# A change to a kernel

A Trainium2 kernel in Tile for eight cores. Each change is traced through the code before it is run; then its result is given, and at the end why.

## The inputs

From the reference program:

~~~python
D_MODEL = 1024
BATCH = 1
SEQ = 2048
DEPTH = 1
HEAD_DIM = 64
A_Q_HEADS = 8
A_KV_HEADS = 2
A_GROUP = A_Q_HEADS // A_KV_HEADS
B_HEADS = 4
B_V_DIM = 2 * HEAD_DIM
A_Q = A_Q_HEADS * HEAD_DIM
A_KV = A_KV_HEADS * HEAD_DIM
B_QK = B_HEADS * 2 * HEAD_DIM
B_V = B_HEADS * B_V_DIM
MIX_WIDTH = A_Q + B_V
IN_WIDTH = A_Q + 2 * A_KV + 2 * B_QK + B_V
D_FF = 4 * D_MODEL
GRID_W = 64
ROPE_THETA = 10000.0
REL_BUCKETS = 32
REL_MAX_DIST = 128
Q_BLOCK = 128
EPS = 1e-6
kernel_name = "hymba_style_gqa_diffattn_encoder_layer"
_drawn_inputs = setup_float32
def setup_float32(seed: int = 0) -> dict:
    key = jax.random.key(0)
    ks = jax.random.split(key, 20)
    f32 = jnp.float32
    nrm = lambda k, shape, s: jax.random.normal(k, shape, f32) * s
    return {
        "x": nrm(ks[0], (BATCH, SEQ, D_MODEL), 1.0),
        "attn_norm_g": 1.0 + nrm(ks[1], (DEPTH, D_MODEL), 0.05),
        "w_in": nrm(ks[2], (DEPTH, D_MODEL, IN_WIDTH), D_MODEL ** -0.5),
        "a_q_norm_g": 1.0 + nrm(ks[3], (DEPTH, HEAD_DIM), 0.05),
        "a_k_norm_g": 1.0 + nrm(ks[4], (DEPTH, HEAD_DIM), 0.05),
        "b_q_norm_g": 1.0 + nrm(ks[5], (DEPTH, HEAD_DIM), 0.05),
        "b_k_norm_g": 1.0 + nrm(ks[6], (DEPTH, HEAD_DIM), 0.05),
        "lambda_q1": nrm(ks[7], (DEPTH, HEAD_DIM), 0.1),
        "lambda_k1": nrm(ks[8], (DEPTH, HEAD_DIM), 0.1),
        "lambda_q2": nrm(ks[9], (DEPTH, HEAD_DIM), 0.1),
        "lambda_k2": nrm(ks[10], (DEPTH, HEAD_DIM), 0.1),
        "b_subln_g": 1.0 + nrm(ks[11], (DEPTH, B_V_DIM), 0.05),
        "rel_bias": nrm(ks[12], (REL_BUCKETS, B_HEADS), 0.5),
        "w_out": nrm(ks[13], (DEPTH, MIX_WIDTH, D_MODEL), MIX_WIDTH ** -0.5),
        "mlp_norm_g": 1.0 + nrm(ks[14], (DEPTH, D_MODEL), 0.05),
        "w_up": nrm(ks[15], (DEPTH, D_MODEL, D_FF), D_MODEL ** -0.5),
        "w_down": nrm(ks[16], (DEPTH, D_FF, D_MODEL), D_FF ** -0.5),
    }
def setup_float32(seed=0):
    import zlib
    import numpy as np
    out = dict(_drawn_inputs(seed))
    spreads = {}
    factors = {'a_q_norm_g': 8.0,
     'a_k_norm_g': 8.0,
     'lambda_k1': 23.44,
     'lambda_q2': 31.866,
     'lambda_k2': 53.156,
     'lambda_q1': 8.0}
    for name, (base, spread) in spreads.items():
        noise = np.random.default_rng([zlib.crc32(name.encode()), seed]).standard_normal(out[name].shape)
        drawn = base * np.exp(spread * noise) if base else spread * noise
        out[name] = __import__('jax').numpy.asarray(drawn.astype(out[name].dtype))
    for name, factor in factors.items():
        out[name] = (out[name] * factor).astype(out[name].dtype)
    return out
def setup_inputs():
    return {k: jnp.asarray(v).astype(jnp.bfloat16) for k, v in setup_float32(0).items()}
~~~

## The kernel

This version passes the check below. Parts that the changes do not touch are left out, as marked.

~~~python
import math
from contextlib import ExitStack
import numpy as np
import ml_dtypes
import concourse.bass as bass
from concourse import mybir
F32 = mybir.dt.float32
BF = mybir.dt.bfloat16
FH = mybir.dt.float16
ACT = mybir.ActivationFunctionType
ALU = mybir.AluOpType
AX = mybir.AxisListType
EPS = 1e-6
LAMBDA_INIT = 0.8 - 0.6 * math.exp(0.0)
GROUPS = [list(range(8))]
LAG = 3
def input_shard_spec():
    return {"x": (None, ("core_a", "core_b", "hbm"), None)}
def _rope_tables():
    half = 32
    inv = (1.0 / (np.float32(10000.0) ** (np.arange(0, half, 2, dtype=np.float32) / np.float32(half)))).astype(np.float32)
    pos = np.arange(2048)
    ar = (pos // 64).astype(np.float32)[:, None] * inv[None, :]
    ac = (pos % 64).astype(np.float32)[:, None] * inv[None, :]
    cr, sr, cc, sc = np.cos(ar), np.sin(ar), np.cos(ac), np.sin(ac)
    c = np.concatenate([cr, cr, cc, cc], axis=1)
    s = np.concatenate([-sr, sr, -sc, sc], axis=1)
    return np.concatenate([c, s], axis=1).astype(np.float32)
def _bucket(rel):
    n = np.abs(rel)
    edges = np.array([12, 16, 23, 32, 46, 64, 91])
    large = 8 + (n[..., None] >= edges).sum(-1)
    return (rel > 0) * 16 + np.where(n < 8, n, np.minimum(large, 15))
# ... lines 34 to 49 left out
def _far_tables():
    t = np.zeros((8, 32, 2304), np.float32)
    for r in range(8):
        t[r, _bucket(np.arange(2304) - 256 * r - 255), np.arange(2304)] = 1.0
    return t.reshape(256, 2304).astype(ml_dtypes.bfloat16)
def _consts():
    c = np.zeros((128, 256), np.float32)
    c[:, 0:128] = np.eye(128)
    c[:, 128:256] = np.eye(128)[::-1]
    return c.astype(ml_dtypes.bfloat16)
def kernel(tc, ins, outs):
    nc = tc.nc
    out = outs[0]
    E_ = mybir.EngineType
    PE = E_.PE
# ... lines 65 to 71 left out
    wf_d = nc.dram_tensor("bias_line_all", [4, 2304], BF)
# ... lines 73 to 75 left out
    w_d = nc.dram_tensor("bias_line", [4, 1024], FH)
    es = ExitStack()
    P0 = es.enter_context(tc.sbuf_pool(name="P0", bufs=1))
    Ws = ExitStack()
    W = Ws.enter_context(tc.sbuf_pool(name="W", bufs=1, side="right"))
    KVs = ExitStack()
    KV = KVs.enter_context(tc.sbuf_pool(name="KV", bufs=1))
    INs = ExitStack()
    IN = INs.enter_context(tc.sbuf_pool(name="IN", bufs=1, side="right"))
    TM = INs.enter_context(tc.sbuf_pool(name="TM", bufs=1, side="right"))
    PS = es.enter_context(tc.psum_pool(name="PS", bufs=3))
    def b2(name, dt=F32):
        return PS.tile([128, 2, 512] if dt == F32 else [128, 2, 1024], dt, name=name, tag="b2")
    def po(name, dt=F32):
        return PS.tile([128, 2, 512] if dt == F32 else [128, 2, 1024], dt, name=name, tag="o", bufs=1)
    warm = P0.tile([128, 1], F32, name="warm")
    nc.vector.memset(warm[:], 1.0)
    wz = P0.tile([128, 512], BF, name="wz")
    nc.vector.memset(wz[:], 0.0)
    wps = b2("ps_warm")
    def warm_pe(n):
        for _ in range(n):
            nc.tensor.matmul(wps[:, 0, 0:96], lhsT=wz[:, 0:128], rhs=wz[:, 0:96], start=True, stop=True)
    qaug = KV.tile([128, 8, 256], FH, name="qaug")
    kaug = KV.tile([128, 2, 8, 256], FH, name="kaug")
    nc.vector.memset(kaug[64:128], 0.0)
    nc.vector.memset(qaug[64:128], 0.0)
    x_sb = P0.tile([128, 2, 1024], BF, name="x_sb")
    xv = ins["x"][0].rearrange("(t p) d -> p t d", p=128)
    w_in = ins["w_in"][0].rearrange("(c p) n -> p c n", p=128)
    cons = P0.tile([128, 256], BF, name="cons")
    gT = IN.tile([16, 128], BF, name="gT")
    w_kva = IN.tile([128, 8, 256], BF, name="w_kva")
    w_qa = IN.tile([128, 8, 512], BF, name="w_qa")
    w_kb = IN.tile([128, 8, 512], BF, name="w_kb")
    w_vb = IN.tile([128, 8, 512], BF, name="w_vb")
    w_qb = IN.tile([128, 8, 512], BF, name="w_qb")
    rope = IN.tile([128, 2, 128], F32, name="rope")
    oneh = IN.tile([32, 1032], BF, name="oneh")
    gb = KV.tile([128, 2, 64], BF, name="gb")
    g2 = KV.tile([128, 2], BF, name="g2")
    lamv = KV.tile([128, 4, 64], BF, name="lamv")
    subg = KV.tile([128, 128], BF, name="subg")
    rb = KV.tile([32, 4], BF, name="rb")
    rbs = KV.tile([32, 4], BF, name="rbs")
    pro = ExitStack()
    two = ExitStack()
    two.enter_context(tc.manual_schedule(engines={E_.Pool, E_.PE}))
    pro.enter_context(tc.manual_schedule(engines={E_.SP, E_.Activation, E_.DVE}))
    warm_pe(74)
    nc.sync.dma_start(out=x_sb[:, 0, :], in_=xv[:, 0, :])
    nc.scalar.dma_start(out=x_sb[:, 1, :], in_=xv[:, 1, :])
    nc.gpsimd.dma_start(out=cons[:], in_=cons_d[:, :])
    nc.scalar.preload_act_table_set("natural_log_exp_and_others")
    nc.sync.dma_start(out=gT[0:8, :], in_=ins["attn_norm_g"][0].rearrange("(c p) -> c p", p=128))
    nc.sync.dma_start(out=gT[8:16, :], in_=ins["mlp_norm_g"][0].rearrange("(c p) -> c p", p=128))
    nc.sync.dma_start(out=w_kva[:], in_=w_in[:, :, 512:768])
    nc.gpsimd.dma_start(out=gb[:, 1, :], in_=ins["a_k_norm_g"][0].partition_broadcast(128))
    nc.gpsimd.dma_start(out=gb[:, 0, :], in_=ins["a_q_norm_g"][0].partition_broadcast(128))
    nc.gpsimd.dma_start(out=rb[:], in_=ins["rel_bias"][:, :])
    frow = IN.tile([128, 256], BF, name="frow")
    nc.gpsimd.dma_start(out=frow[:, 0:64], in_=ins["b_q_norm_g"][0].partition_broadcast(128))
    nc.gpsimd.dma_start(out=frow[:, 64:128], in_=ins["b_k_norm_g"][0].partition_broadcast(128))
    nc.gpsimd.dma_start(out=frow[:, 128:256], in_=ins["rel_bias"].rearrange("b h -> (b h)").partition_broadcast(128))
    pid_s = nc.sync.partition_id()
    nc.sync.dma_start(
        out=rope[:], in_=rope_d[bass.ds(pid_s * 256, 256), :].rearrange("(t p) c -> p t c", p=128)
    )
    nc.sync.dma_start(out=w_qa[:], in_=w_in[:, :, 0:512])
    nc.sync.dma_start(out=oneh[:], in_=oneh_d[bass.ds(pid_s * 32, 32), :])
    nc.sync.dma_start(out=w_kb[:], in_=w_in[:, :, 1280:1792])
    nc.sync.dma_start(out=w_vb[:], in_=w_in[:, :, 1792:2304])
    nc.sync.dma_start(out=w_qb[:], in_=w_in[:, :, 768:1280])
    ident = cons[:, 0:128]
    antih = P0.tile([128, 128], FH, name="antih")
    identh = P0.tile([128, 128], FH, name="identh")
    nc.vector.tensor_copy(out=identh[:], in_=ident)
    nc.vector.tensor_copy(out=antih[:], in_=cons[:, 128:256])
    onesc = P0.tile([128, 1], BF, name="onesc")
    nc.vector.memset(onesc[:], 1.0)
    recvA = KV.tile([128, 8, 516], FH, name="recvA")
    recvBt = KV.tile([128, 2, 8, 1028], BF, name="recvBt")
    recvB = [recvBt[:, i] for i in range(2)]
    sendA = IN.tile([128, 516], FH, name="sendA")
    sendB = [IN.tile([128, 1028], BF, name="sendB%d" % i) for i in range(2)]
# ... lines 161 to 165 left out
    qpair = KV.tile([128, 4, 256], FH, name="qpair")
    qbT = KV.tile([128, 4, 256], BF, name="qbT")
    mpad = KV.tile([128, 2, 66], BF, name="mpad")
    mhalf = KV.tile([128, 16], F32, name="mhalf")
    nc.gpsimd.memset(mhalf[:], -0.5)
    nc.gpsimd.memset(mpad[:], 0.0)
    epsc = P0.tile([128, 1], F32, name="epsc")
    nc.vector.memset(epsc[:], EPS)
    def rsqrt_act(ms, n, pool, tag):
        a = pool.tile([128, n], F32, name="rsa", tag=tag)
        nc.scalar.activation(out=a[:], in_=ms, func=ACT.Ln, bias=epsc[:])
        nc.scalar.activation(out=a[:], in_=a[:], func=ACT.Exp, scale=-0.5)
        return a
    gcol = P0.tile([128, 16], F32, name="gcol")
    xT = IN.tile([128, 8, 256], FH, name="xT")
    ssx = TM.tile([128, 2], F32, name="x_ss")
    rx = []
    for tb in range(2):
        junk = TM.tile([128, 1024], BF, name="x_sq%d" % tb, tag="x_sq")
# ... lines 185 to 189 left out
    for tb in range(2):
        dg = TM.tile([128, 128], FH, name="dg%d" % tb)
        nc.vector.tensor_scalar(out=dg[:], in0=ident, scalar1=rx[tb][:], scalar2=None, op0=ALU.mult)
        dgs.append(dg)
    for tb in range(2):
        ps = b2("ps_x%d" % tb)
        for c in range(8):
            nc.tensor.matmul(
                ps[:, c // 4, (c % 4) * 128:(c % 4 + 1) * 128], lhsT=x_sb[:, tb, c * 128:(c + 1) * 128], rhs=dgs[tb][:],
                start=True, stop=True,
            )
        if tb == 0:
            pg = po("pg", BF)
            nc.tensor.transpose(pg[:, 0, 0:16], gT[:], ident[0:16, 0:16])
            nc.vector.tensor_copy(out=gcol[:], in_=pg[:, 0, 0:16])
        warm_pe(8 + 12 * tb)
# ... lines 206 to 216 left out
    ropeq = IN.tile([128, 2, 2, 64], FH, name="ropeq")
    ropek = IN.tile([128, 2, 2, 64], FH, name="ropek")
    def fold_rope(tab, gi, scl):
        g = gb[:, gi, :]
        gs = IN.tile([128, 2, 64], F32, name="gs%d" % gi)
        nc.vector.tensor_scalar(out=gs[:, 0, :], in0=g, scalar1=scl, scalar2=None, op0=ALU.mult)
        gv = g.rearrange("p (a b c) -> p a b c", a=2, b=2)
        gw = gs[:, 1, :].rearrange("p (a b c) -> p a b c", a=2, b=2)
        nc.vector.tensor_scalar(out=gw[:, :, 0, :], in0=gv[:, :, 1, :], scalar1=scl, scalar2=None, op0=ALU.mult)
        nc.vector.tensor_scalar(out=gw[:, :, 1, :], in0=gv[:, :, 0, :], scalar1=scl, scalar2=None, op0=ALU.mult)
        nc.vector.tensor_tensor(
            out=tab[:], in0=rope[:].rearrange("p t (a d) -> p t a d", a=2),
            in1=gs[:].unsqueeze(1).to_broadcast([128, 2, 2, 64]), op=ALU.mult
        )
    fold_rope(ropek, 1, 1.0)
    fb = IN.tile([128, 192], F32, name="fb")
# ... lines 233 to 237 left out
    fm = IN.tile([128, 2], F32, name="fm")
    nc.vector.tensor_reduce(out=fm[:, 0:1], in_=fb[:, 0:64], axis=AX.X, op=ALU.max)
    nc.vector.tensor_reduce(out=fm[:, 1:2], in_=fb[:, 64:192], axis=AX.X, op=ALU.max)
    fi = P0.tile([1, 2], I32, name="fi")
    ff = KV.tile([128, 1], F32, name="ff")
    nc.vector.tensor_scalar(
        out=ff[:], in0=fm[:, 0:1], scalar1=fm[:, 1:2], scalar2=60.0, op0=ALU.add, op1=ALU.is_lt
    )
    nc.vector.tensor_copy(out=fi[:, 0:1], in_=ff[0:1, :])
    nc.vector.tensor_scalar(out=rbs[:], in0=rb[:], scalar1=ff[0:32, :], scalar2=None, op0=ALU.mult)
    def proj(w, n, name, ps=None, part=range(16)):
        if ps is None:
            ps = b2(name)
        for tb in range(2):
            for c in range(8):
                if tb * 8 + c not in part:
                    continue
                nc.tensor.matmul(
                    ps[:, tb, 0:n], lhsT=xT[:, c, tb * 128:(tb + 1) * 128], rhs=w[:, c, 0:n], start=(c == 0), stop=(c == 7)
                )
        return ps
    def hn_sq(src, n, name):
        sq = TM.tile([128, 2, n, 64], F32, name=name + "_sq", tag="sq%d" % n)
        nc.scalar.activation(out=sq[:], in_=src, func=ACT.Square, scale=0.125)
        return sq
    def hn_r(sq, n, name, eng=nc.vector):
        ms = TM.tile([128, 2 * n], F32, name=name + "_ms", tag="ms%d" % n)
        eng.tensor_reduce(
            out=ms[:], in_=sq[:].rearrange("p t h d -> p (t h) d"), axis=AX.X, op=ALU.add
        )
        return rsqrt_act(ms[:], 2 * n, TM, "hn%d" % n)
    def hn_xn(src, r, n, name, dt):
        xn = TM.tile([128, 2, n, 64], dt, name=name + "_xn", tag="xn%d%s" % (n, dt))
        rv = r[:].rearrange("p (t h) -> p t h", t=2)
        nc.vector.tensor_tensor(
            out=xn[:], in0=src, in1=rv.unsqueeze(3).to_broadcast([128, 2, n, 64]), op=ALU.mult
        )
        return xn
    def do_rope(xn, tab, n, name):
        t1 = TM.tile([128, 2, n, 64], FH, name=name + "_t1", tag="t1%d" % n)
        t2 = TM.tile([128, 2, n, 64], FH, name=name + "_t2", tag="t2%d" % n)
        if n == 8:
            ob = TM.tile([128, 4, 2, 2, 64], FH, name=name + "_ro", tag="ro%d" % n)
        else:
            ob = TM.tile([128, 2, n, 64], FH, name=name + "_ro", tag="ro%d" % n)
# ... lines 283 to 296 left out
        if n == 8:
            for tb in range(2):
                nc.vector.tensor_tensor(
                    out=ob[:].rearrange("p j t k d -> p t k j d")[:, tb],
                    in0=t1[:, tb].rearrange("p (k j) d -> p k j d", k=2),
                    in1=t2[:, tb].rearrange("p (k j) d -> p k j d", k=2), op=ALU.add
                )
        else:
            nc.vector.tensor_tensor(out=ob[:], in0=t1[:], in1=t2[:], op=ALU.add)
        return ob
    PA = KVs.enter_context(tc.sbuf_pool(name="PA", bufs=2))
    mps = {}
    def a_max(g):
        j, u = g // 8, g % 8
        tb, ch = u // 4, u % 4
        if ch == 0:
            mps[j, tb] = PA.tile([128, 2, 4], F32, name="mp", tag="mp")
        mp = mps[j, tb]
        ps = b2("ps_mx")
        for kk in range(2):
            nc.tensor.matmul(
                ps[:, kk, :],
                lhsT=qpair[kk * 64:(kk + 1) * 64, j, tb * 128:(tb + 1) * 128],
                rhs=recvA[kk * 64:(kk + 1) * 64, ch * 2:ch * 2 + 2, 0:256],
                start=True,
                stop=True,
            )
        nc.vector.tensor_reduce(out=mp[:, :, ch], in_=ps[:], axis=AX.X, op=ALU.max)
        if ch == 3:
            nc.vector.tensor_reduce(out=mpad[:, tb, 64:66], in_=mp[:], axis=AX.X, op=ALU.max)
    def a_aug(j, tb):
        ps = b2("ps_mt")
        nc.tensor.matmul(ps[0:66, 0, 0:128], lhsT=mpad[:, tb, :], rhs=ident, start=True, stop=True)
        nc.vector.tensor_scalar(
            out=qaug[64:66, :, tb * 128:(tb + 1) * 128].rearrange("p (k j) q -> p k j q", k=2)[:, :, j, :],
            in0=ps[64:66, 0, 0:128].unsqueeze(1).to_broadcast([2, 2, 128]),
            scalar1=-1.0 / 64, scalar2=None, op0=ALU.mult,
        )
    def hv(ps, n):
        return ps[:, :, 0:n * 64].rearrange("p t (h d) -> p t h d", h=n)
    def transpose8(tp, bank, src, idt):
        for tb in range(2):
            xf = src[:, tb].rearrange("p n d -> p (n d)")
            for h in range(4):
                nc.tensor.transpose(
                    tp[:, bank, h * 256 + tb * 128:h * 256 + (tb + 1) * 128], xf[:, h * 128:(h + 1) * 128], idt
                )
    def bias_lines():
        wl = IN.tile([4, 1024], FH, name="wl")
        ps = b2("p_w")
        for i in range(2):
            nc.tensor.matmul(ps[0:4, i, :], lhsT=rbs[:], rhs=oneh[:, i * 512:(i + 1) * 512], start=True, stop=True)
        nc.scalar.copy(out=wl[:], in_=ps[0:4].rearrange("p a b -> p (a b)"))
        nc.sync.dma_start(out=w_d[:, :], in_=wl[:])
        rbb = IN.tile([32, 4, 128], BF, name="rbb")
        nc.gpsimd.tensor_copy(out=rbb[:], in_=rbs[:].unsqueeze(2).to_broadcast([32, 4, 128]))
        return rbb
    def hankel(start, n):
        v = w_d[:, bass.ds(start, n)]
        return bass.AP(v.tensor, v.offset, [[1, 128], [1024, 4], [1, n]])
    hk = KV.tile([128, 4, 640], FH, name="hk")
    cfar = KV.tile([128, 4, 8], F32, name="cfar")
    ebias = KV.tile([128, 4, 768], BF, name="ebias")
    def near_bias(h):
        ps = b2("p_e%d" % h)
        nc.tensor.matmul(ps[:, 0, 0:256], lhsT=antih[:], rhs=hk[:, h, 128:384], start=True, stop=True)
        nc.tensor.matmul(ps[:, 0, 256:512], lhsT=antih[:], rhs=hk[:, h, 0:256], start=True, stop=True)
        nc.tensor.matmul(ps[:, 1, 0:256], lhsT=antih[:], rhs=hk[:, h, 384:640], start=True, stop=True)
        nc.scalar.activation(out=ebias[:, h, :], in_=ps[:].rearrange("p a b -> p (a b)")[:, 0:768], func=ACT.Exp)
    def hn_copy(ps, n, name):
        pc = TM.tile([128, 2, n, 64], F32, name=name + "_pc", tag="pc%d" % n)
        nc.scalar.copy(out=pc[:], in_=hv(ps, n))
        return pc, hn_sq(pc[:], n, name)
    def hn_apply(pc, r, n, name, eng):
        xn = TM.tile([128, 2, n, 64], BF, name=name + "_xn", tag="xnr%d" % n)
        rv = r[:].rearrange("p (t h) -> p t h", t=2)
        for tb in range(2):
            eng.tensor_tensor(
                out=xn[:, tb], in0=pc[:, tb], in1=rv[:, tb].unsqueeze(2).to_broadcast([128, n, 64]), op=ALU.mult
            )
        return xn
    with tc.collective(replica_groups=GROUPS, shared_outs=[recvA[:], recvBt[:]], sems=3) as cc:
# ... lines 379 to 386 left out
        kr = do_rope(xn, ropek, 2, "ka")
        tp = po("tp_ka", FH)
        for tb in range(2):
            nc.tensor.transpose(tp[:, 0, tb * 128:(tb + 1) * 128], kr[:, tb].rearrange("p n d -> p (n d)"), identh[:])
        proj(w_qa, 512, "p_qa", pqa, range(13, 16))
        nc.vector.tensor_copy(out=sendA[:, 0:256], in_=tp[:, 0, 0:256])
        sqa = hn_sq(hv(pqa, 8), 8, "qa")
        cc.remote_dma_broadcast_einops(recvA[:], sendA[:], remote_sem=semA, repeat="R p f -> S p R f")
        cc.wait_inc(semA, 16, acquire=[recvA[:]])
        rbb = bias_lines()
        nc.sync.dma_start(out=kaug[64:66].rearrange("p k s t -> p (k s t)"), in_=krow_d[:, :])
        for i, k in enumerate(["b_q_norm_g", "b_k_norm_g"]):
            for c in range(2):
# ... lines 400 to 411 left out
        pvb = proj(w_vb, 512, "p_vb", None, range(0, 8))
        tp = po("tp_qp", FH)
        for j in range(4):
            for tb in range(2):
                nc.tensor.transpose(
                    tp[:, 0, j * 256 + tb * 128:j * 256 + (tb + 1) * 128],
                    qr[:, j, tb].rearrange("p k d -> p (k d)"), identh[:],
                )
        proj(w_vb, 512, "p_vb", pvb, range(8, 16))
        nc.scalar.copy(out=qpair[:, 0, :], in_=tp[:, 0, 0:256])
        nc.scalar.copy(out=qpair[:, 1:4, :].rearrange("p j t -> p (j t)"), in_=tp[:, 0, 256:1024])
        rk = hn_r(sqk, 8, "kb")
        xk = hn_apply(pck, rk, 8, "kb", nc.gpsimd)
        nc.sync.dma_start(out=kaug[0:64, 0], in_=recvA[0:64, :, 0:256])
        nc.sync.dma_start(out=kaug[0:64, 1], in_=recvA[64:128, :, 0:256])
        nc.sync.dma_start(out=qaug[0:64, 0:4, :], in_=qpair[0:64, :, :])
        nc.sync.dma_start(out=qaug[0:64, 4:8, :], in_=qpair[64:128, :, :])
# ... lines 429 to 436 left out
        proj(w_qb, 512, "p_qb", pqb, range(3, 7))
        tp = po("tp_kb", BF)
        transpose8(tp, 0, xk, ident)
        for i in range(2):
            nc.scalar.copy(out=sendB[i][:, 0:512], in_=tp[:, 0, i * 512:(i + 1) * 512])
            cc.remote_dma_broadcast_einops(recvB[i], sendB[i][:], remote_sem=semB[i], repeat="R p f -> S p R f")
        for i in range(2):
            cc.wait_inc(semB[i], 16, acquire=[recvB[i]])
        gate_t = P0.tile([1, 1], BF, name="gate")
        nc.gpsimd.tensor_copy(out=gate_t[:], in_=sendB[1][0:1, 0:1])
    w_out_sb = W.tile([128, 8, 1024], BF, name="w_out_sb")
    nc.gpsimd.tensor_copy(out=w_out_sb[0:1, 0, 0:1], in_=gate_t[:])
    nc.sync.dma_start(out=w_out_sb[:], in_=ins["w_out"][0].rearrange("(c p) n -> p c n", p=128))
    gqk = KV.tile([128, 1], F32, name="gqk")
    nc.gpsimd.tensor_tensor(out=gqk[:], in0=g2[:, 0:1], in1=g2[:, 1:2], op=ALU.mult)
    gqz = KV.tile([128, 1], F32, name="gqz")
    nc.gpsimd.tensor_scalar(out=gqk[:], in0=gqk[:], scalar1=0.125, scalar2=None, op0=ALU.mult)
    nc.gpsimd.tensor_scalar(out=gqz[:], in0=gqk[:], scalar1=-1.0 / 64, scalar2=None, op0=ALU.add)
    nc.gpsimd.tensor_tensor(out=gqz[:], in0=gqz[:], in1=ff[:], op=ALU.mult)
    nc.gpsimd.tensor_scalar(out=gqz[:], in0=gqz[:], scalar1=1.0 / 64, scalar2=None, op0=ALU.add)
    subz = KV.tile([128, 128], BF, name="subz")
    nc.gpsimd.tensor_scalar(out=subz[:], in0=subg[:], scalar1=ff[:], scalar2=None, op0=ALU.mult)
    a_max(2)
    neglam = KV.tile([128, 1], F32, name="neglam")
    lp = KV.tile([128, 2, 64], F32, name="lp")
    ls = KV.tile([128, 2], F32, name="ls")
    le = KV.tile([128, 2], F32, name="le")
    nc.vector.tensor_tensor(out=lp[:], in0=lamv[:, 0:2, :], in1=lamv[:, 2:4, :], op=ALU.mult)
    nc.vector.tensor_reduce(out=ls[:], in_=lp[:], axis=AX.X, op=ALU.add)
    nc.scalar.activation(out=le[:], in_=ls[:], func=ACT.Exp)
    nc.gpsimd.tensor_tensor(out=neglam[:], in0=le[:, 1:2], in1=le[:, 0:1], op=ALU.subtract)
    nc.gpsimd.tensor_scalar(out=neglam[:], in0=neglam[:], scalar1=-LAMBDA_INIT, scalar2=None, op0=ALU.add)
    proj(w_qb, 512, "p_qb", pqb, range(7, 12))
    a_max(3)
    proj(w_qb, 512, "p_qb", pqb, range(12, 16))
    ps = po("p_cf")
    for h in range(4):
        nc.tensor.matmul(ps[:, 0, h * 8:h * 8 + 8], lhsT=rbb[:, h, :], rhs=oneh[:, 1024:1032], start=True, stop=True)
    nc.scalar.activation(out=cfar[:].rearrange("p h r -> p (h r)"), in_=ps[:, 0, 0:32], func=ACT.Exp)
    pcq, sqq = hn_copy(pqb, 8, "qb")
    a_aug(0, 0)
    rq = hn_r(sqq, 8, "qb")
    xq = hn_apply(pcq, rq, 8, "qb", nc.gpsimd)
    pro.close()
    def qb_transpose():
        tp = b2("tp_qb", BF)
        transpose8(tp, 0, xq, ident)
        nc.scalar.activation(
            out=qbT[:].rearrange("p h t -> p (h t)"), in_=tp[:, 0, :], func=ACT.Copy, scale=gqz[:]
        )
    w_up_sb = {}
    w_up = ins["w_up"][0].rearrange("(c p) n -> p c n", p=128)
    def load_up(pool, i, gate=True):
        t = pool.tile([128, 8, 1024], BF, name="w_up_sb%d" % i)
        if gate:
            nc.gpsimd.tensor_copy(out=t[0:1, 0, 0:1], in_=gate_t[:])
        nc.sync.dma_start(out=t[:], in_=w_up[:, :, i * 1024:(i + 1) * 1024])
        w_up_sb[i] = t
    Us = ExitStack()
    ATs = ExitStack()
    pools = {}
    def open_pools():
        INs.close()
        U = Us.enter_context(tc.sbuf_pool(name="U", bufs=1, side="right", reuse_waits="tile"))
        load_up(U, 0)
        load_up(U, 1)
        pools["PB"] = ATs.enter_context(tc.sbuf_pool(name="PB", bufs=2, side="right", reuse_waits="tile"))
    mixed = P0.tile([128, 2, 1024], BF, name="mixed")
    mixA = mixed[:, :, 0:512].rearrange("p t (k j e) -> p t k j e", k=2, j=4)
    slots = {}
    for e in (nc.vector, nc.gpsimd):
        p_ = e.partition_id()
        slots[e] = (e, e.snap(p_), e.snap((p_ + 7) % 8), e.snap((p_ + 1) % 8))
    ptB = {}
    def b_scores(h, s):
        if s == 0:
            ptB[h] = pools["PB"].tile([128, 8, 2, 2, 256], BF, name="ptB", tag="ptB")
        pt = ptB[h]
        st = b2("stB")
        for kt in range(2):
            for c in range(2):
                nc.tensor.matmul(
                    st[:, c, kt * 256:(kt + 1) * 256],
                    lhsT=recvB[h // 2][c * 64:(c + 1) * 64, s, (h % 2) * 256 + kt * 128:(h % 2) * 256 + kt * 128 + 128],
                    rhs=qbT[c * 64:(c + 1) * 64, h, :],
                    start=True,
                    stop=True,
                )
        nc.scalar.activation(
            out=pt[:, s, :, :, :].rearrange("p c k q -> p (c k q)"),
            in_=st[:].rearrange("p c q -> p (c q)"),
            func=ACT.Exp,
        )
    def b_vscale(h):
        for t in range(2):
            vo = 512 + t * 258 + (h % 2) * 129
            v = recvB[h // 2][:, :, vo:vo + 129]
            nc.gpsimd.tensor_tensor(
                out=v, in0=v, in1=cfar[:, h, :].unsqueeze(2).to_broadcast([128, 8, 129]), op=ALU.mult
            )
    def b_fix(h):
        pt = ptB[h]
        def fix(eng, sl, kt0, kt1, q0, q1, e0, e1):
            a = pt[:, bass.ds(sl, 1), :, kt0:kt1, q0:q1].rearrange("p s c k q -> p (s c) (k q)")
            e = ebias[:, h, e0:e1].unsqueeze(1).to_broadcast([128, 2, e1 - e0])
            eng.tensor_tensor(out=a, in0=a, in1=e, op=ALU.mult)
        (dv, sm, _, _), (gp, _, sl_, sr) = slots[nc.vector], slots[nc.gpsimd]
        fix(dv, sm, 0, 2, 0, 256, 0, 512)
        fix(gp, sl_, 1, 2, 0, 128, 512, 640)
        fix(gp, sr, 0, 1, 128, 256, 640, 768)
    started = set()
    uid = [0]
    def acc(o, bank, ap, lhsT, rhs, last):
        key = (uid[0], bank)
        nc.tensor.matmul(
            ap, lhsT=lhsT, rhs=rhs, start=key not in started, stop=last, skip_group_check=True
        )
        started.add(key)
    def b_pv(h, s, o):
        pt = ptB[h]
        for kt in range(2):
            vofs = 512 + kt * 258 + (h % 2) * 129
            for i in range(4):
                bank, ofs = (0, i * 129) if i < 3 else (1, 0)
                acc(
                    o, bank, o[:, bank, ofs:ofs + 129], pt[:, s, i // 2, kt, (i % 2) * 128:(i % 2 + 1) * 128],
                    recvB[h // 2][:, s, vofs:vofs + 129], s == 7 and kt == 1,
                )
    osBs = {}
    def b_evac(h, o):
        os_ = PA.tile([128, 4, 129], F32, name="osB", tag="osB", bufs=2)
        nc.vector.tensor_copy(out=os_[:, 0:3, :], in_=o[:, 0, 0:387].rearrange("p (i e) -> p i e", i=3))
        nc.vector.tensor_copy(out=os_[:, 3, :], in_=o[:, 1, 0:129])
        osBs[h] = os_
    def b_post(h, dst=None, gain=None):
        os_ = osBs[h]
        if dst is None:
            dst, gain = mixed[:, :, 512 + h * 128:512 + (h + 1) * 128], subz
        r = PA.tile([128, 4], F32, name="rB", tag="rB")
        nc.vector.reciprocal(out=r[:], in_=os_[:, :, 128])
        yield
        nc.vector.tensor_scalar(out=r[:, 2:4], in0=r[:, 2:4], scalar1=neglam[:], scalar2=None, op0=ALU.mult)
        yield
        ob = PA.tile([128, 2, 128], F32, name="obB", tag="obB", bufs=1)
        for qb in range(2):
            t = PA.tile([128, 128], F32, name="tB", tag="tB")
            nc.vector.tensor_scalar(out=t[:], in0=os_[:, qb, 0:128], scalar1=r[:, qb:qb + 1], scalar2=None, op0=ALU.mult)
            yield
            nc.vector.scalar_tensor_tensor(
                out=ob[:, qb, :], in0=os_[:, 2 + qb, 0:128], scalar=r[:, 2 + qb:3 + qb], in1=t[:], op0=ALU.mult, op1=ALU.add
            )
            yield
        yc = PA.tile([128, 2, 128], F32, name="ycB", tag="ycB", bufs=1)
        nc.vector.tensor_scalar(out=yc[:], in0=ob[:], scalar1=-(2.0 ** 72), scalar2=2.0 ** 72, op0=ALU.max, op1=ALU.min)
        yield
        sq = PA.tile([128, 2, 128], F32, name="sqB", tag="sqB", bufs=1)
        nc.vector.scalar_tensor_tensor(out=sq[:], in0=yc[:], scalar=2.0 ** -64, in1=yc[:], op0=ALU.mult, op1=ALU.mult)
        yield
        ss = PA.tile([128, 2], F32, name="ssB", tag="ssB")
        nc.vector.tensor_reduce(out=ss[:], in_=sq[:], axis=AX.X, op=ALU.add)
        yield
        fin = PA.tile([128, 2], F32, name="finB", tag="finB")
        nc.vector.tensor_scalar(
            out=fin[:], in0=ss[:], scalar1=2.0 ** 64, scalar2=1.0 - LAMBDA_INIT, op0=ALU.is_lt, op1=ALU.mult
        )
        yield
        ms = PA.tile([128, 2], F32, name="msB", tag="msB")
        nc.vector.tensor_scalar(out=ms[:], in0=ss[:], scalar1=2.0 ** 64, scalar2=2.0 ** 57, op0=ALU.min, op1=ALU.mult)
        yield
        nc.vector.tensor_scalar(out=ms[:], in0=ms[:], scalar1=EPS, scalar2=None, op0=ALU.add)
        yield
        rr = PA.tile([128, 2], F32, name="rrB", tag="rrB")
        nc.gpsimd.tensor_tensor(out=rr[:], in0=ms[:], in1=mhalf[:, 0:2], op=ALU.pow)
        yield
        nc.vector.tensor_tensor(out=rr[:], in0=rr[:], in1=fin[:], op=ALU.mult)
        yield
        for qb in range(2):
            nc.vector.scalar_tensor_tensor(
                out=dst[:, qb, :], in0=ob[:, qb, :], scalar=rr[:, qb:qb + 1],
                in1=gain[:], op0=ALU.mult, op1=ALU.mult,
            )
            yield
    ptA = {}
    def a_scores(j, u):
        tb, kv, half = u // 4, (u // 2) % 2, u % 2
        h = kv * 4 + j
        st = b2("stA")
        for i in range(8):
            nc.tensor.matmul(
                st[:, i // 4, (i % 4) * 128:(i % 4 + 1) * 128],
                lhsT=kaug[:, kv, half * 4 + i // 2, (i % 2) * 128:(i % 2 + 1) * 128],
                rhs=qaug[:, h, tb * 128:(tb + 1) * 128],
                start=True,
                stop=True,
            )
        pt = PA.tile([128, 8, 128], BF, name="ptA", tag="ptA", bufs=LAG + 3)
# ... lines 633 to 636 left out
    def a_pv(j, u, o):
        tb, kv, half = u // 4, (u // 2) % 2, u % 2
        pt = ptA[j, u]
        ofs = 129 + (kv * 2 + tb) * 65
        for i in range(8):
            vofs = 256 + (i % 2) * 130 + kv * 65
            acc(
                o, 1, o[:, 1, ofs:ofs + 65], pt[:, i, :],
                recvA[:, half * 4 + i // 2, vofs:vofs + 65].bitcast(BF), half == 1 and i == 7,
            )
    def a_evac(j, o):
        ov = o[:, 1, 129:389].rearrange("p (k t e) -> p t k e", k=2, t=2)
        r = PA.tile([128, 2, 2], F32, name="rA", tag="rA")
        nc.vector.reciprocal(out=r[:], in_=ov[:, :, :, 64])
        nc.vector.tensor_tensor(
            out=mixA[:, :, :, j, :], in0=ov[:, :, :, 0:64], in1=r[:].unsqueeze(3).to_broadcast([128, 2, 2, 64]), op=ALU.mult
        )
    mixT = P0.tile([128, 8, 256], BF, name="mixT")
    xps = {}
    def xacc(d, cs):
        if d // 4 not in xps:
            xps[d // 4] = b2("x1T%d" % (d // 4))
        t = xps[d // 4]
        uid[0] = 100 + d // 4
        ap = t[:, (d % 4) // 2, (d % 2) * 256:(d % 2 + 1) * 256]
        for c in cs:
            if c < 0:
                for tb in range(2):
                    acc(t, (d % 4) // 2, ap[:, tb * 128:(tb + 1) * 128], x_sb[:, tb, d * 128:(d + 1) * 128], ident, False)
            else:
                acc(t, (d % 4) // 2, ap, w_out_sb[:, c, d * 128:(d + 1) * 128], mixT[:, c, :], c == 7)
    def mix_t(c0, n, tp=None):
        tp = b2("tp_mix", BF) if tp is None else tp
        for c in range(c0, c0 + n):
            for tb in range(2):
                nc.tensor.transpose(
                    tp[:, 0, (c - c0) * 256 + tb * 128:(c - c0) * 256 + (tb + 1) * 128],
                    mixed[:, tb, c * 128:(c + 1) * 128], ident,
                )
        nc.scalar.copy(out=mixT[:, c0:c0 + n, :].rearrange("p c t -> p (c t)"), in_=tp[:, 0, 0:n * 256])
    with two:
        o = None
        post = None
        for w in range(-LAG, 33):
            v = w + LAG
# ... lines 682 to 693 left out
                a_max(gm)
            if w >= 0 and u == 1:
                o = po("acc")
            uid[0] = st_ if u > 0 else st_ - 1
            if w >= 1:
                sl, ul = (w - 1) // 8, (w - 1) % 8
                a_pv(sl, ul, o)
                if sl >= 1:
                    for sb in {0: (), 1: (0,), 2: (1,), 3: (2,), 4: (3,), 5: (4, 5), 6: (6,), 7: (7,)}[ul]:
                        b_pv(sl - 1, sb, o)
            if u == 0 and w > 0:
                a_evac(st_ - 1, o)
                if st_ >= 2:
                    b_evac(st_ - 2, o)
                    post = b_post(st_ - 2)
            if u >= 2 and post is not None:
                for _ in range(4):
                    next(post, None)
            for gm in gms:
                if gm <= 32 and gm % 4 == 0 and gm > 8:
                    a_aug((gm - 4) // 8, ((gm - 4) // 4) % 2)
            if v == 1:
                qb_transpose()
            if v == 2:
                open_pools()
            if w >= 0 and u == 1 and st_ < 4:
                near_bias(st_)
                b_vscale(st_)
            if w >= 0 and u == 7 and st_ < 4:
                b_fix(st_)
        for _ in post:
            pass
        for d in range(8):
            xacc(d, (-1,))
        o = po("acc")
        uid[0] = 50
        for s_ in range(8):
            b_pv(3, s_, o)
        b_evac(3, o)
        for _ in b_post(3):
            pass
        mix_t(0, 4)
        for d in range(3):
            xacc(d, range(4))
        mix_t(4, 3, po("tp_mix3", BF))
        for d in range(3, 8):
            xacc(d, range(4))
        for d in range(8):
            xacc(d, range(4, 7))
        mix_t(7, 1)
        for d in range(8):
            xacc(d, (7,))
    safe = nc.values_load(
        fi[:, 0:1], min_val=0, max_val=1, skip_runtime_bounds_check_because="a comparison's result is 0 or 1"
    )
    with tc.If(safe == 0, preferred_fallthrough_block=False), tc.sbuf_pool(name="SL", bufs=1, side="right") as SL:
        s1 = pools["PB"].tile([128, 8192], BF, name="s1", tag="ptB")
        onef, wlf = s1[0:32, 0:2304], s1[0:4, 2304:4608]
        nc.sync.dma_start(out=onef, in_=onef_d[bass.ds(pid_s * 32, 32), :])
        ps = b2("ps_sl")
        tp = po("tp_sl", BF)
        for i in range(5):
            n = min(512, 2304 - i * 512)
            nc.tensor.matmul(ps[0:4, 0, 0:n], lhsT=rb[:], rhs=onef[:, i * 512:i * 512 + n], start=True, stop=True)
            nc.vector.tensor_copy(out=wlf[:, i * 512:i * 512 + n], in_=ps[0:4, 0, 0:n])
        nc.sync.dma_start(out=wf_d[:, :], in_=wlf)
        cm = SL.tile([128, 2], F32, name="cm")
        nc.vector.memset(cm[:], 0.0)
        for c in range(2):
            nc.vector.tensor_scalar(
                out=cm[c * 64:(c + 1) * 64, c:c + 1], in0=gqk[c * 64:(c + 1) * 64, :], scalar1=64.0, scalar2=None,
                op0=ALU.mult,
            )
        hf4 = SL.tile([128, 4, 2176], BF, name="hf4")
        nc.sync.dma_start(out=hf4[:], in_=bass.AP(wf_d[:, :].tensor, 0, [[1, 128], [2304, 4], [1, 2176]]))
        s2 = pools["PB"].tile([128, 8192], BF, name="s2", tag="ptB")
        sf, pf = s1[:, 0:4096].bitcast(F32), s1[:, 4096:6144]
        pt = s1[:, 6144:8192].rearrange("p (k q) -> p k q", k=16)
        kf = s2[:, 0:2048].rearrange("p (s k) -> p s k", s=8)
        vf = s2[:, 2048:2048 + 2064].rearrange("p (s t e) -> p s t e", s=8, t=2)
        hf = s2[:, 4112:4112 + 2048]
        osf = SL.tile([128, 4, 129], F32, name="osf")
        osBs[4] = osf
        yf = SL.tile([128, 2, 128], BF, name="yf")
        qz = SL.tile([128, 128], BF, name="qz")
        mx = SL.tile([128, 3], F32, name="mx")
        with tc.For_i(0, 2) as g, tc.For_i(0, 2) as hh:
            nc.vector.tensor_copy(out=kf, in_=recvBt[:, bass.ds(g, 1), :, bass.ds(hh * 256, 256)])
            for kt in range(2):
                nc.vector.tensor_copy(
                    out=vf[:, :, kt, :], in_=recvBt[:, bass.ds(g, 1), :, bass.ds(hh * 129 + (512 + kt * 258), 129)]
                )
            with tc.For_i(0, 2) as c, tc.For_i(0, 2) as qb:
                nc.vector.tensor_copy(out=hf, in_=hf4[:, bass.ds(g * 2 + hh, 1), bass.ds(128 - qb * 128, 2048)])
                nc.vector.tensor_scalar(
                    out=qz[:], in0=qbT[:, bass.ds(g * 2 + hh, 1), bass.ds(qb * 128, 128)], scalar1=cm[:, bass.ds(c, 1)],
                    scalar2=None, op0=ALU.mult,
                )
                for b in range(2):
                    for a in range(2):
                        k0 = b * 2 + a
                        nc.tensor.matmul(
                            ps[:, a, :], lhsT=qz[:], rhs=kf[:, 2 * k0:2 * k0 + 2, :], start=True, stop=False
                        )
                        nc.tensor.matmul(
                            ps[:, a, :], lhsT=cons[:, 128:256], rhs=hf[:, k0 * 512:(k0 + 1) * 512], start=False, stop=True
                        )
                    nc.scalar.copy(out=sf[:, b * 1024:(b + 1) * 1024], in_=ps[:].rearrange("p a k -> p (a k)"))
                nc.vector.tensor_reduce(out=mx[:, 0:1], in_=sf, axis=AX.X, op=ALU.max)
                nc.vector.tensor_scalar(out=mx[:, 1:2], in0=mx[:, 0:1], scalar1=-1.0, scalar2=None, op0=ALU.mult)
                nc.scalar.activation(out=pf, in_=sf, func=ACT.Exp, bias=mx[:, 1:2])
                for kt in range(16):
                    nc.tensor.transpose(
                        tp[:, kt // 8, (kt % 8) * 128:(kt % 8 + 1) * 128], pf[:, kt * 128:(kt + 1) * 128], ident
                    )
                nc.vector.tensor_copy(out=pt.rearrange("p k q -> p (k q)"), in_=tp[:].rearrange("p a b -> p (a b)"))
                for kt in range(16):
                    nc.tensor.matmul(
                        ps[:, 0, 0:129], lhsT=pt[:, kt, :], rhs=vf[:, kt // 2, kt % 2, :], start=(kt == 0), stop=(kt == 15)
                    )
                nc.vector.tensor_copy(out=osf[:, bass.ds(c * 2 + qb, 1), :], in_=ps[:, 0, 0:129])
            for _ in b_post(4, yf, subg):
                pass
            nc.vector.tensor_copy(out=mixed[:, :, bass.ds(512 + g * 256 + hh * 128, 128)], in_=yf[:])
        mix_t(4, 4, tp)
        with tc.For_i(4, 8) as c:
            for d in range(8):
                nc.tensor.matmul(
                    xps[d // 4][:, (d % 4) // 2, (d % 2) * 256:(d % 2 + 1) * 256],
                    lhsT=w_out_sb[:, bass.ds(c, 1), d * 128:(d + 1) * 128], rhs=mixT[:, bass.ds(c, 1), :],
                    start=False, stop=True, skip_group_check=True,
                )
    ATs.close()
    KVs.close()
    ML = es.enter_context(tc.sbuf_pool(name="ML", bufs=1, reuse_waits="tile"))
    MT = es.enter_context(tc.sbuf_pool(name="MT", bufs=2, reuse_waits="tile"))
    hT = ML.tile([128, 8, 256], BF, name="hT")
    sqT = ML.tile([128, 8, 256], BF, name="sqT")
    x1b = ML.tile([128, 8, 256], BF, name="x1b")
    x1 = ML.tile([128, 2, 1024], F32, name="x1")
    for d in range(8):
        ap = xps[d // 4][:, (d % 4) // 2, (d % 2) * 256:(d % 2 + 1) * 256]
        if d % 2:
            nc.scalar.activation(out=hT[:, d, :], in_=ap, func=ACT.Copy, scale=gcol[:, 8 + d:9 + d])
        else:
            nc.vector.tensor_scalar(out=hT[:, d, :], in0=ap, scalar1=gcol[:, 8 + d:9 + d], scalar2=None, op0=ALU.mult)
    for i in range(2):
        v = xps[i][:].rearrange("p a b -> p (a b)")
        nc.vector.tensor_copy(out=x1b[:, i * 4:i * 4 + 4, :].rearrange("p c t -> p (c t)"), in_=v)
        nc.scalar.activation(
            out=sqT[:, i * 4:i * 4 + 4, :].rearrange("p c t -> p (c t)"), in_=v, func=ACT.Square, scale=1.0 / 32
        )
    load_up(ML, 2, False)
    load_up(ML, 3, False)
    w_dn = []
    for i in range(4):
        t = ML.tile([128, 8, 1024], BF, name="w_dn%d" % i)
        nc.sync.dma_start(
            out=t[:], in_=ins["w_down"][0].rearrange("(c p) n -> p c n", p=128)[:, i * 8:(i + 1) * 8, :]
        )
        w_dn.append(t)
    uT = ML.tile([128, 32, 256], BF, name="uT")
    def up(f4):
        ps = b2("ps_u")
        order = [(k, c) for k in range(4) for c in range(8)]
        if f4 == 0:
            order.sort(key=lambda kc: (kc[1], kc[0]))
        for k, c in order:
            f = f4 * 4 + k
            nc.tensor.matmul(
                ps[:, k // 2, (k % 2) * 256:(k % 2 + 1) * 256],
                lhsT=w_up_sb[f // 8][:, c, (f % 8) * 128:(f % 8 + 1) * 128],
                rhs=hT[:, c, :],
                start=(c == 0 and (f4 > 0 or k % 2 == 0)),
                stop=(c == 7),
                skip_group_check=(f4 == 0),
            )
        ur = MT.tile([128, 1024], BF, name="ur", tag="ur")
# ... lines 872 to 875 left out
    r2 = P0.tile([128, 2], F32, name="r2")
    with tc.manual_schedule(engines={PE}):
        up(0)
        up(1)
        ps = po("ps_ss")
        for tb in range(2):
            for c in range(8):
                nc.tensor.matmul(
                    ps[:, 0, tb:tb + 1], lhsT=sqT[:, c, tb * 128:(tb + 1) * 128], rhs=onesc[:],
                    start=(c == 0), stop=(c == 7),
                )
        nc.vector.tensor_scalar(out=r2[:], in0=ps[:, 0, 0:2], scalar1=EPS, scalar2=None, op0=ALU.add)
        nc.vector.reciprocal(out=r2[:], in_=r2[:])
        for tb in range(2):
            tp = po("tp_x1", BF)
            for c in range(8):
                nc.tensor.transpose(tp[:, 0, c * 128:(c + 1) * 128], x1b[:, c, tb * 128:(tb + 1) * 128], ident)
            nc.vector.tensor_copy(out=x1[:, tb, :], in_=tp[:, 0, :])
            up(2 + tb)
        for f4 in range(4, 8):
            up(f4)
    ysb = ML.tile([128, 2, 1024], BF, name="ysb")
    Us.close()
    YP = es.enter_context(tc.sbuf_pool(name="YP", bufs=1, side="right", reuse_waits="tile"))
    pieces = [(0, 0, 512), (0, 512, 512), (1, 0, 512), (1, 512, 256), (1, 768, 256)]
    yall = [YP.tile([128, 8, n], BF, name="yall%d" % i) for i, (_, _, n) in enumerate(pieces)]
    with tc.collective(replica_groups=GROUPS, shared_outs=[y[:] for y in yall], sems=len(pieces)) as cc:
        for i, (tb, d0, n) in enumerate(pieces):
            ps = b2("ps_d")
            for f in range(32):
                nc.tensor.matmul(
                    ps[:, 0, 0:n], lhsT=uT[:, f, tb * 128:(tb + 1) * 128], rhs=w_dn[f // 8][:, f % 8, d0:d0 + n],
                    start=(f == 0), stop=(f == 31),
                )
            nc.vector.scalar_tensor_tensor(
                out=ysb[:, tb, d0:d0 + n], in0=ps[:, 0, 0:n], scalar=r2[:, tb:tb + 1], in1=x1[:, tb, d0:d0 + n],
                op0=ALU.mult, op1=ALU.add,
            )
            cc.remote_dma_broadcast_einops(
# ... lines 915 to 923 left out
~~~

## The check

Each version is built for the chip and then run in the instruction-level simulator with its race detector on. The run must end, and the outputs must be finite and agree with the reference within bounds. A version can fail by a data race, a semaphore race, a deadlock, NaN or inf, wrong values, a read of memory that it has not written, or a refusal by the build. The simulator fills memory that was never written with NaN and refuses most reads of bytes that still belong to an earlier tile. Tile gives a tile its slot at its first write; tiles of one tag take their slots in the order in which the code first writes them, while other ready work may be reordered; a deadlock over slots is found when the kernel is built. The race detector takes semaphore waits and drains, with what follows from them, as order. Queue order serves between TensorE's matmuls and transposes, except in the row-tile case below; on another engine it does not order a compute instruction's write after an earlier compute instruction's read, whatever the distance. It also counts as data races, when nothing orders them, two engines on one PSUM bank and 32-partition quadrant, reads included; two matmuls from different row tiles of one tiling mode into one bank and quadrant; and two Pool instructions in which different Q7 cores both read or both write the same 16 partitions, the cores being counted from each operand's start partition. A wait on an engine's compute instruction covers its earlier compute instructions. Most reads of SBUF or PSUM bytes last written under another tensor's name are refused, padding included.

## Change 1, to the kernel above

~~~diff
--- before.py
+++ after.py
@@ -502,6 +502,8 @@
         load_up(U, 1)
         pools["PB"] = ATs.enter_context(tc.sbuf_pool(name="PB", bufs=2, side="right", reuse_waits="tile"))
     mixed = P0.tile([128, 2, 1024], BF, name="mixed")
+    slow = P0.tile([128, 2, 512], BF, name="slow")
+    nc.gpsimd.memset(slow[:], 0.0)
     mixA = mixed[:, :, 0:512].rearrange("p t (k j e) -> p t k j e", k=2, j=4)
     slots = {}
     for e in (nc.vector, nc.gpsimd):
@@ -721,28 +723,6 @@
                 b_vscale(st_)
             if w >= 0 and u == 7 and st_ < 4:
                 b_fix(st_)
-        for _ in post:
-            pass
-        for d in range(8):
-            xacc(d, (-1,))
-        o = po("acc")
-        uid[0] = 50
-        for s_ in range(8):
-            b_pv(3, s_, o)
-        b_evac(3, o)
-        for _ in b_post(3):
-            pass
-        mix_t(0, 4)
-        for d in range(3):
-            xacc(d, range(4))
-        mix_t(4, 3, po("tp_mix3", BF))
-        for d in range(3, 8):
-            xacc(d, range(4))
-        for d in range(8):
-            xacc(d, range(4, 7))
-        mix_t(7, 1)
-        for d in range(8):
-            xacc(d, (7,))
     safe = nc.values_load(
         fi[:, 0:1], min_val=0, max_val=1, skip_runtime_bounds_check_because="a comparison's result is 0 or 1"
     )
@@ -751,7 +731,7 @@
         onef, wlf = s1[0:32, 0:2304], s1[0:4, 2304:4608]
         nc.sync.dma_start(out=onef, in_=onef_d[bass.ds(pid_s * 32, 32), :])
         ps = b2("ps_sl")
-        tp = po("tp_sl", BF)
+        tp = b2("tp_sl", BF)
         for i in range(5):
             n = min(512, 2304 - i * 512)
             nc.tensor.matmul(ps[0:4, 0, 0:n], lhsT=rb[:], rhs=onef[:, i * 512:i * 512 + n], start=True, stop=True)
@@ -766,12 +746,12 @@
             )
         hf4 = SL.tile([128, 4, 2176], BF, name="hf4")
         nc.sync.dma_start(out=hf4[:], in_=bass.AP(wf_d[:, :].tensor, 0, [[1, 128], [2304, 4], [1, 2176]]))
-        s2 = pools["PB"].tile([128, 8192], BF, name="s2", tag="ptB")
+        ra = recvA[:].rearrange("p r f -> p (r f)").bitcast(BF)
         sf, pf = s1[:, 0:4096].bitcast(F32), s1[:, 4096:6144]
         pt = s1[:, 6144:8192].rearrange("p (k q) -> p k q", k=16)
-        kf = s2[:, 0:2048].rearrange("p (s k) -> p s k", s=8)
-        vf = s2[:, 2048:2048 + 2064].rearrange("p (s t e) -> p s t e", s=8, t=2)
-        hf = s2[:, 4112:4112 + 2048]
+        kf = ra[:, 0:2048].rearrange("p (s k) -> p s k", s=8)
+        vf = ra[:, 2048:2048 + 2064].rearrange("p (s t e) -> p s t e", s=8, t=2)
+        hf = kaug[:].rearrange("p k s t -> p (k s t)").bitcast(BF)[:, 0:2048]
         osf = SL.tile([128, 4, 129], F32, name="osf")
         osBs[4] = osf
         yf = SL.tile([128, 2, 128], BF, name="yf")
@@ -814,15 +794,35 @@
                 nc.vector.tensor_copy(out=osf[:, bass.ds(c * 2 + qb, 1), :], in_=ps[:, 0, 0:129])
             for _ in b_post(4, yf, subg):
                 pass
-            nc.vector.tensor_copy(out=mixed[:, :, bass.ds(512 + g * 256 + hh * 128, 128)], in_=yf[:])
-        mix_t(4, 4, tp)
-        with tc.For_i(4, 8) as c:
-            for d in range(8):
-                nc.tensor.matmul(
-                    xps[d // 4][:, (d % 4) // 2, (d % 2) * 256:(d % 2 + 1) * 256],
-                    lhsT=w_out_sb[:, bass.ds(c, 1), d * 128:(d + 1) * 128], rhs=mixT[:, bass.ds(c, 1), :],
-                    start=False, stop=True, skip_group_check=True,
-                )
+            nc.vector.tensor_copy(out=slow[:, :, bass.ds(g * 256 + hh * 128, 128)], in_=yf[:])
+        nc.vector.tensor_copy(out=mixed[:, :, 512:768], in_=slow[:, :, 0:256])
+    with tc.manual_schedule(engines={PE, E_.Pool}):
+        for d in range(8):
+            xacc(d, (-1,))
+        for _ in post:
+            pass
+        nc.vector.tensor_tensor(out=mixed[:, :, 768:896], in0=mixed[:, :, 768:896], in1=slow[:, :, 256:384], op=ALU.add)
+        o = po("acc")
+        uid[0] = 50
+        for s_ in range(4):
+            b_pv(3, s_, o)
+        mix_t(0, 4)
+        for s_ in range(4, 8):
+            b_pv(3, s_, o)
+        b_evac(3, o)
+        mix_t(4, 3)
+        for _ in b_post(3):
+            pass
+        nc.vector.tensor_tensor(out=mixed[:, :, 896:1024], in0=mixed[:, :, 896:1024], in1=slow[:, :, 384:512], op=ALU.add)
+        for d in range(8):
+            xacc(d, range(4))
+        for d in range(5):
+            xacc(d, range(4, 7))
+        mix_t(7, 1)
+        for d in range(5, 8):
+            xacc(d, range(4, 7))
+        for d in range(8):
+            xacc(d, (7,))
     ATs.close()
     KVs.close()
     ML = es.enter_context(tc.sbuf_pool(name="ML", bufs=1, reuse_waits="tile"))
~~~

### Trace

1. Hunks in order.
 - Hunk 1: new `slow`, [128, 2, 512] BF in P0 (2048 bytes per partition), zeroed by a Pool memset.
 - Hunk 2: the tail of the `with two` block goes (rest of `post`, the `x` terms, `b_pv(3)`, `b_post(3)`, the `mix_t` and `xacc` calls).
 - Hunk 3: `tp_sl` moves from tag "o" to tag "b2".
 - Hunk 4: `s2` (tag ptB) goes; `kf` and `vf` become views of `recvA`, `hf` a view of `kaug`.
 - Hunk 5: the If writes `slow`, then `mixed[:, :, 512:768]`; its `mix_t(4, 4, tp)` and matmul loop go. The tail returns after the If, under `manual_schedule(engines={PE, E_.Pool})`, with two DVE adds of `slow` into `mixed`.

2. `slow`: who writes it before the first read? `nc.gpsimd.memset(slow[:], 0.0)` covers all 1024 elements of each partition. The adds read columns 256:384 and 384:512 of both halves; the If's copy reads 0:256. The memset's operand starts at partition 0, so core k writes 16k..16k+15, as for its full-height neighbours on Pool. Pool reaches SBUF. Closed.

3. Space, since P0 stays open to the end. Small tiles are padded to 32 bytes.
 - P0: wz 1024, x_sb 4096, cons 512, antih and identh 512, mixed 4096, mixT 4096, about 256 of small tiles, slow 2048: 16640.
 - KV: qaug 4096, kaug 8192, recvA 8256, recvBt 32896, qpair 2048, qbT 2048, hk 5120, ebias 6144, the rest about 2560: 71360.
 - PA: ptA 6 x 2048 = 12288, osB 4160, obB, ycB, sqB and tB 1024 each, small ones 448: 20992.
 - Right side during the If: W 16384, U 32768, PB 2 x 16384 = 32768, SL 20320 (hf4 17408, osf 2080, the rest 832).
 - Total 211232. The Trainium skill's SBUF page gives 224 KiB less 16 KiB of DMA scratch, about 208 KiB = 212992. About 1,600 bytes remain.

4. The MLP stage: ML holds hT, sqT, x1b and ysb (4 x 4096), x1 8192, two w_up 32768, four w_dn 65536, uT 16384: 139264. MT's `ur` is 4096, W 16384, U 32768, P0 16640: 209152, also below about 212,800. A further tile in an omitted line could alter either sum; the printed tiles fit.

5. Slots of ptB, two of them. `ptB[0]` takes slot 0, `ptB[1]` slot 1, `ptB[2]` slot 0, `ptB[3]` slot 1. `s1` is the fifth and needs the slot of `ptB[2]`. Is that free? Its last reader is `b_pv(2, 7, o)` at w = 32 (sl = 3, ul = 7), before the If. `ptB[3]` is now read after the If, so a sixth tile would have waited for a reader behind it; `s2` is that tile and it is gone. No cycle.

6. Is `recvA` or `kaug` still wanted when the If overwrites it? `a_scores` finishes before the last `a_pv(3, 7, o)` at w = 32, which is also the last read of `recvA`. The later `b_pv(3)` reads `ptB[3]` and `recvB[1]`, which lies in `recvBt`. The If only reads `recvBt`. The arrivals in `recvA` were awaited by `cc.wait_inc(semA, 16, ...)`. Extents: recvA has 8 x 516 = 4128 elements, the views need 2048 + 2064 = 4112; kaug has 4096 and `hf` needs 2048. FH to BF is the same width. The views keep the old operand shapes.

7. PSUM: tag b2 has three slots, o one. In the If `ps_sl` and `tp_sl` hold two of b2. Afterwards `xacc(d, (-1,))` makes x1T0 and x1T1, leaving one slot for the three `mix_t` tiles in turn, each freed by `nc.scalar.copy(out=mixT...)`. Before the If, could `xps` still hold two slots, so that `tp_sl` made a fourth? The old early `xacc` calls are removed, so at entry b2 has no long-lived tile. The `acc` tile waits on `a_evac(3)` and `b_evac(2)`, both emitted at w = 32. No wait points forward.

8. Generator state. At w = 24 `post = b_post(1)` begins; six trips with u = 2..7 give 24 `next` calls against 16 yields, so it is exhausted. At w = 32 `post = b_post(2)` is made and not advanced, as u = 0. Does the If's `b_post(4, yf, subg)` disturb it? It uses `osBs[4]`; `osBs[2]` stays in its osB slot, and the If makes no osB tile. The body of `b_post(2)` runs at `for _ in post`, so its obB, ycB and sqB tiles come after those of the If, in code order.

9. Accumulation flags. `xacc` sets uid to 100 or 101; `uid[0] = 50` follows. First trip s = 0, kt = 0: i = 0 starts bank 0 and i = 3 starts bank 1. `mix_t(0, 4)` between s = 3 and s = 4 leaves uid alone, so s = 4..7 continue under (50, 0) and (50, 1) without a new start; stop falls at s = 7, kt = 1. In x1T0, d = 0, tb = 0 starts bank 0, and d = 1's columns find cleared bits and overwrite, as the skill's PSUM page allows for disjoint columns. d = 2 starts bank 1. Later `xacc` calls find the keys present and add.

10. Order under the manual schedule. PE: x terms, b_pv 0-3, mix_t(0,4), b_pv 4-7, mix_t(4,3), xacc 0..3, xacc(4..6) for d 0-4, mix_t(7,1), the remainder. `mix_t(4, 3)` needs `b_post(2)` and its add: DVE work with one Pool `pow`, none behind later PE work. Pool's next `pow`, for `b_post(3)`, needs `b_evac(3)`, which needs b_pv 4-7, already earlier on PE. Each `xacc` chunk follows its `mix_t`: 0..3, then 4..6, then 7; every d receives each chunk once.

11. Values. Fast path: heads 2 and 3 are written with gain `subz`, then a BF zero is added, which changes no finite value. The adds have both inputs in SBUF from partition 0, legal on DVE; an elementwise BF add is no reduction, and `do_rope` has a half-precision one. Slow path: ff = 0 makes subz 0, so heads 2 and 3 are zero plus `slow`; heads 0 and 1 come from the If's copy to 512:768, and nothing later rewrites them. Four chunks enter once, so dropping the If's extra matmuls does not lose a term. For these inputs the B norm gains are not enlarged, so the If should be skipped.

12. Removed waits: those tied to the If's `mix_t` and matmul loop go with their accesses. The `hT` reads of `xps` now follow PE work outside the If, a plain dependency. A skipped If leaves `slow`, `recvA` and `mixed` in known states, since their writers lie before it. Instructions after the If that depend on work before it rely on Tile's own semaphores, and between TensorE's matmuls and transposes on queue order.

13. Weighing. No read lacks a writer, no slot wait points forward, the groups keep their flags, and the values agree on both paths. The riskiest new access is `b_pv(3)` reading `ptB[3]` after an If that allocates from the same tag; the removal of `s2` closes it. The residual risk is the space margin of about 1,600 bytes, which unseen lines could use up. The forecast is a pass.

Verdict before the run: it passes the check (chance of passing: 80 in 100).

### Result

The version passed the check.

## Why change 1 passed

A near version deadlocked:

~~~text
concourse.bass_interp.DeadlockException: Deadlock detected!
Tile s1_1931 (needed by I-1927, BassTileConditionalBlock from kernel.py::729) is waiting for a slot of tag 'ptB' of pool 'PB' (bufs=2); only 1 of that tag's slots is held (by ptB_1622), but this control-flow block can't start until as many are free as its body uses.
If the tiles on a line above must be live at the same time, raise bufs= for their tag or give some of them another tag.
Core 0, ins I-2089, InstMatmult from kernel.py::553 deadlocked waiting for instruction I-2023, InstMatmult from kernel.py::786 to start in instruction I-2089
[cut]
~~~

From that version to this one:

~~~diff
--- before.py
+++ after.py
@@ -747,10 +747,10 @@
         hf4 = SL.tile([128, 4, 2176], BF, name="hf4")
         nc.sync.dma_start(out=hf4[:], in_=bass.AP(wf_d[:, :].tensor, 0, [[1, 128], [2304, 4], [1, 2176]]))
-        s2 = pools["PB"].tile([128, 8192], BF, name="s2", tag="ptB")
+        ra = recvA[:].rearrange("p r f -> p (r f)").bitcast(BF)
         sf, pf = s1[:, 0:4096].bitcast(F32), s1[:, 4096:6144]
         pt = s1[:, 6144:8192].rearrange("p (k q) -> p k q", k=16)
-        kf = s2[:, 0:2048].rearrange("p (s k) -> p s k", s=8)
-        vf = s2[:, 2048:2048 + 2064].rearrange("p (s t e) -> p s t e", s=8, t=2)
-        hf = s2[:, 4112:4112 + 2048]
+        kf = ra[:, 0:2048].rearrange("p (s k) -> p s k", s=8)
+        vf = ra[:, 2048:2048 + 2064].rearrange("p (s t e) -> p s t e", s=8, t=2)
+        hf = kaug[:].rearrange("p k s t -> p (k s t)").bitcast(BF)[:, 0:2048]
         osf = SL.tile([128, 4, 129], F32, name="osf")
         osBs[4] = osf
~~~

`b_pv(3, s_, o)` now stands after the If, so `ptB[3]` stays live across it. `PB` has two slots of tag `ptB`. `ptB[3]` keeps one until those matmuls have read it; the other, held by `ptB[2]`, is free after `b_pv(2, 7, o)` in the last loop trip. The body may therefore take only one tile of that tag, and it takes only `s1`.

The near version still had `s2` there, so its body used two. Its message states the rule: the block "can't start until as many are free as its body uses", while `ptB_1622` holds a slot (likely `ptB[3]`). I-2089, a matmul after the If (likely in `acc`), waited for I-2023, likely a matmul inside the body, and the body waited for the slot that the `b_pv(3)` reads after it would release; `acc` also serves the x terms, so I-2089 need not be one of those reads. Replacing `s2` by views of `recvA` and `kaug` removes the second claim.

The views hold because `a_pv(3, 7, o)` is the last printed reader of `recvA`, `kaug` is no longer needed once the A scores are done, and later `b_pv` reads only `recvBt` and `ptB[3]`. They need 4112 of `recvA`'s 4128 elements and 2048 of `kaug`'s 4096. In the kernel before the change both tiles could stay, since `b_pv(3)` preceded the If.

On a chip. No chip run of this version is shown, and a pass in the simulator leaves that open.

The trace in hindsight. The forecast was right. Step 5 decided it: `s2` "would have waited for a reader behind it". The near version's message confirms that, and adds that the whole block waits for all its slots before it starts.

One clause of step 12 is false: the writers of `mixed` do not all lie before the If, since `b_post(2)`, `b_post(3)` and the two adds write columns 768:1024 after it. Nothing reads those columns before then, so the forecast is untouched. 

The recounted totals stand: 211232 and 209152 bytes against about 212,800, 16 yields in `b_post`. Step 11's "the If should be skipped" rests on the left-out lines that fill `fb`, and step 6's end of `a_scores` on partly left-out loop lines. The pass settles the doubt about the margin of about 1,600 bytes. Whether the arm ran is not shown, so its values on the slow path are not shown to have been checked.

To carry over. When work that reads a pooled tile moves behind a Tile If and cannot be scheduled before it, count the slots of its tag: the tiles still live across the If that its body does not use plus the slots the body uses must fit in bufs, or the build deadlocks. Scratch moved onto old buffers needs each one's last reader before the If.
